# A change to a kernel

A Trainium2 kernel in Tile. Each change is traced through the code before it is run; then its result is given, and at the end why.

## The inputs

From the reference program:

~~~python
D_MODEL = 1024
BATCH = 1
SEQ = 1024
DEPTH = 1
DEC_BATCH = 8
DEC_SEQ = 1
PAST_LEN = 8192
PAGE_SIZE = 128
D_CONV = D_MODEL // 2
CONF_KERNEL = 31
N_HEADS = 8
HEAD_K = 128
HEAD_V = 128
QK_DIM = N_HEADS * HEAD_K
V_DIM = N_HEADS * HEAD_V
QKV_DIM = 2 * QK_DIM + V_DIM
SHORT_CONV = 4
CHUNK = 64
D_FF = 4 * D_MODEL
N_MOD = 6
EPS = 1e-6
IN_SIZES = (2 * D_CONV, QKV_DIM, V_DIM, N_HEADS, N_HEADS, D_MODEL, D_MODEL)
IN_OFFSETS = tuple(int(o) for o in np.cumsum(IN_SIZES)[:-1])
D_IN = int(sum(IN_SIZES))
kernel_name = 'hybrid_conformer_gdn_step'
_first_inputs = setup_inputs
_narrow_inputs = setup_inputs
~~~

The reference program's inputs, by name, type and shape:

~~~text
x_prompt: float32 [1, 1024, 1024]
x_sample: float32 [8, 1, 1024]
c_prompt: float32 [1, 1024]
c_sample: float32 [8, 1024]
state_conf_conv: float32 [1, 8, 30, 512]
state_qkv_conv: float32 [1, 8, 3, 3072]
state_delta: float32 [1, 8, 8, 128, 128]
w_ada: float32 [1, 1024, 6144]
b_ada: float32 [1, 6144]
norm1_w: float32 [1, 1024]
w_in: float32 [1, 1024, 7184]
conf_dw_w: float32 [1, 31, 512]
conf_dw_b: float32 [1, 512]
conf_ln_w: float32 [1, 512]
conf_ln_b: float32 [1, 512]
w_conf_out: float32 [1, 512, 1024]
gdn_conv_w: float32 [1, 4, 3072]
a_log: float32 [1, 8]
dt_bias: float32 [1, 8]
gdn_norm_w: float32 [1, 128]
w_gdn_out: float32 [1, 1024, 1024]
w_o: float32 [1, 1024, 1024]
norm2_w: float32 [1, 1024]
w_ff1: float32 [1, 1024, 4096]
w_ff2: float32 [1, 4096, 1024]
final_norm_w: float32 [1024]
~~~

## The kernel

This version passes the check below. Parts that the changes do not touch are left out, as marked.

~~~python
from contextlib import ExitStack
import heapq
import concourse.bass as bass
import concourse.tile as tile
from concourse import mybir
F32 = mybir.dt.float32
F32R = mybir.dt.float32r
AF = mybir.ActivationFunctionType
ALU = mybir.AluOpType
AX = mybir.AxisListType
PSUM = bass.MemoryType.PSUM
DRAM = bass.MemoryType.DRAM
D = 1024
S = 1024
B = 8
T = S + B
NG = T // 3
H = 8
C = 128
NC = S // C
DC = 512
KC = 31
DFF = 4096
EPS = 1e-6
SL = 1064
OFF = dict(u=0, ug=512, q=1024, k=2048, v=3072, z=4096, ba=5120, ga=5136, gb=6160)
def _tokens(side):
    out, grp = [], None
    for w in side.replace("(", " ( ").replace(")", " ) ").split():
        if w == "(":
            grp = []
        elif w == ")":
            out.append(grp)
            grp = None
        elif grp is not None:
            grp.append(w)
        else:
            out.append([w])
    return out
def _reshape(shape, pat, sizes):
    lhs, rhs = (_tokens(x) for x in pat.split("->"))
    dim = dict(sizes)
    for n, names in zip(shape, lhs):
        known, miss = 1, None
        for w in names:
            if w in dim:
                known *= dim[w]
# ... lines 48 to 58 left out
class Ref:
    def __init__(self, t, chain, box, shape):
        self.t, self.chain, self.box, self.shape = t, chain, box, shape
    def _ext(self, step, shape, box=None):
        return Ref(self.t, self.chain + (step,), box or self.box, shape)
    def __getitem__(self, idx):
        idx = idx if isinstance(idx, tuple) else (idx,)
        shape, box = [], []
        for i, n in enumerate(self.shape):
            x = idx[i] if i < len(idx) else slice(None)
            if isinstance(x, int):
                box.append((x, x + 1))
            else:
                a, b, _ = x.indices(n)
                shape.append(b - a)
                box.append((a, b))
        return self._ext(("[]", idx, {}), shape, None if self.chain else box)
    def rearrange(self, pat, **k):
        return self._ext(("rearrange", (pat,), k), _reshape(self.shape, pat, k))
    def bitcast(self, dt):
        return self._ext(("bitcast", (dt,), {}), self.shape)
    def unsqueeze(self, d):
        return self._ext(("unsqueeze", (d,), {}), self.shape[:d] + [1] + self.shape[d:])
    def to_broadcast(self, s):
        return self._ext(("to_broadcast", (s,), {}), list(s))
    def partition_broadcast(self, n):
        return self._ext(("partition_broadcast", (n,), {}), [n] + self.shape)
    def free(self):
        n = 1
        for x in self.shape[1:]:
            n *= x
        return n
    def real(self):
        ap = self.t.ap
        for name, a, k in self.chain:
            ap = ap[a] if name == "[]" else getattr(ap, name)(*a, **k)
        return ap
class Tile(Ref):
    def __init__(self, cls, shape, dtype, name):
        super().__init__(self, (), [(0, n) for n in shape], list(shape))
        self.cls, self.dtype, self.name = cls, dtype, name
        self.acc, self.left, self.ap, self.slot, self.end = [], 0, None, None, 0.0
class Op:
    __slots__ = ("alts", "prio", "idx", "tiles", "preds", "succs", "npred", "avail", "start", "eng", "fin", "table", "done")
ENG = ("PE", "ACT", "DVE", "POOL", "SP")
HOP = 0.2
TABLE = {AF.Exp: "exp", AF.Silu: "silu", AF.Tanh: "", AF.Sqrt: "sqrt"}
def _overlap(a, b):
    for (p, q), (r, s) in zip(a, b):
        if q <= r or s <= p:
            return False
    return True
class Plan:
    def __init__(self, tc, rings, caps):
        self.tc, self.nc = tc, tc.nc
        self.rings, self.caps = rings, caps
        self.ops, self.prio, self.grp = [], 0.0, None
        self.touch, self.after, self.last = (), (), None
        self.now = {e: 0.0 for e in ENG}
        self.slots = {r: {i: 0.0 for i in range(n)} for r, (_, n) in rings.items()}
        self.used = {}
        self.hw = {"PE": tc.nc.tensor, "ACT": tc.nc.scalar, "DVE": tc.nc.vector, "POOL": tc.nc.gpsimd, "SP": tc.nc.sync}
        self.dma = 0.0
        self.tab = None
        self.n = 0
        self.late = {}
    def tile(self, cls, shape, name, dtype=F32):
        return Tile(cls, shape, dtype, name)
    def cost(self, eng, m, args, kw, refs, out):
        if m == "dma_start":
            n = 4
            for x in next((r.shape for r in refs if r.t.cls != "dram"), [128, 768]):
                n *= x
            return n / 345e3
        if eng == "PE":
            if m == "transpose":
                return max(0.107, args[0].free() / 1200.0) if args[0].shape[0] > 32 else 0.03
            rhs, n = kw["rhs"], kw["rhs"].free()
            if rhs.t.dtype == F32R:
                return max(n / 2400.0 + 0.003, 0.06)
            k = kw["lhsT"].shape[0]
            return max(4 * n / 2400.0, 0.214) if k > 64 else (0.08 if k > 32 else 0.034)
        n = out.free()
        if m in ("tensor_reduce", "tensor_tensor_reduce"):
            n = max(r.free() for r in refs)
        if eng == "ACT":
            return 0.05 + n / 1130.0 + (0.13 if kw.get("accum_out") is not None else 0.0)
        if eng == "DVE":
            fast = m in ("tensor_scalar", "tensor_copy", "memset") and all(r.t.cls not in ("mm", "x", "s") for r in refs)
            if m == "reciprocal":
                return 0.1 + n * 5.0 / 960
            return 0.13 + n / (1920.0 if fast else 960.0)
        if m == "tensor_tensor" and ALU.pow in args:
            return 0.05 + 0.164 * n
        if m == "tensor_tensor":
            return 0.05 + n * 0.0022
        return 0.06 + n * 0.001 * (3.6 if m == "tensor_copy" and n < 512 else 1.0)
    def call(self, eng, m, args, kw):
        refs = [x for x in list(args) + list(kw.values()) if isinstance(x, Ref)]
        out = args[0] if args and isinstance(args[0], Ref) else kw.get("out")
        outs = [x for x in (out, kw.get("accum_out")) if isinstance(x, Ref)]
        return (m, args, kw), outs, refs, self.cost(eng, m, args, kw, refs, out), m
    def add(self, alts, reads, writes):
        op = Op()
        op.alts, op.prio, op.idx, op.done = alts, self.prio, self.n, False
        self.n += 1
        op.preds, op.succs, op.tiles, op.table = set(), [], [], None
# ... lines 166 to 171 left out
        for w, refs in ((False, reads), (True, writes)):
            for r in refs:
                for q, box, qw in r.t.acc:
                    if (w or qw) and q is not op and _overlap(box, r.box):
                        op.preds.add(q)
        for w, refs in ((False, reads), (True, writes)):
            for r in refs:
                if w:
                    r.t.acc = [x for x in r.t.acc if not all(c <= a and b <= d for (a, b), (c, d) in zip(x[1], r.box))]
                r.t.acc.append((op, r.box, w))
                if r.t not in seen:
# ... lines 183 to 190 left out
        self.touch = ()
        op.preds.update(self.after)
        self.after = ()
        self.last = op
        op.preds = [q for q in op.preds]
        self.ops.append(op)
        return op
    def rec(self, eng, m, args, kw):
        c, outs, refs, dur, _ = self.call(eng, m, args, kw)
        reads = [r for r in refs if not any(r is o for o in outs)]
        if self.grp is not None:
            g = self.grp
            g[0].append(c)
            g[1].extend(reads)
            g[2].extend(outs)
            g[3] += dur
            return None
        return self.add({eng: ([c], dur)}, reads, outs)
    def group(self, eng):
        plan = self
        class G:
            def __enter__(self):
                plan.grp = [[], [], [], 0.0]
            def __exit__(self, *a):
                g, plan.grp = plan.grp, None
                def uniq(refs):
                    res = {}
                    for r in refs:
                        res[(id(r.t), tuple(r.box))] = r
                    return list(res.values())
                plan.add({eng: (g[0], g[3])}, uniq(g[1]), uniq(g[2]))
        return G()
    def any(self, *calls):
        alts = {}
        for eng, m, args, kw in calls:
            c, outs, refs, dur, _ = self.call(eng, m, args, kw)
            alts[eng] = ([c], dur)
        return self.add(alts, [r for r in refs if not any(r is o for o in outs)], outs)
    def fits(self, op, t):
        need = {}
        for x in op.tiles:
            if x.slot is None and x.cls in self.caps:
                ring, cap = self.caps[x.cls]
                u = self.used.get(x.cls, 0) + need.get(x.cls, 0)
# ... lines 235 to 241 left out
        for r, k in byring.items():
            if sum(1 for f in self.slots[r].values() if f is not None and f <= t + 1e-9) < k:
                return False
        return True
    def place(self, op, t):
        for x in op.tiles:
            if x.slot is None:
                if x.cls in self.caps:
                    ring = self.caps[x.cls][0]
                    f, i = min((f, i) for i, f in self.slots[ring].items() if f is not None)
                    self.slots[ring][i] = None
                    x.slot = (ring, i)
                    self.used[x.cls] = self.used.get(x.cls, 0) + 1
                else:
                    x.slot = (x.cls, None)
    def run(self, name=""):
        ops, self.ops = self.ops, []
        for op in ops:
            op.preds = [q for q in op.preds]
            op.npred = sum(1 for q in op.preds if not q.done)
            for q in op.preds:
                if not q.done:
                    q.succs.append(op)
        cand = {e: [] for e in ENG}
        events = []
        seq = 0
        def ready(op):
            nonlocal seq
            op.avail = 0.0
            for q in op.preds:
                same = len(op.alts) == 1 and q.eng in op.alts and q.eng != "SP"
                op.avail = max(op.avail, q.fin + (0.0 if same else HOP))
            seq += 1
            heapq.heappush(events, (op.avail, seq, op))
        for op in ops:
            if op.npred == 0:
                ready(op)
        todo = len(ops)
        t = min(self.now.values())
        order = []
        while todo:
            while events and events[0][0] <= t + 1e-9:
                _, _, x = heapq.heappop(events)
                if isinstance(x, Op):
                    for e in x.alts:
                        cand[e].append(x)
            placed = False
            for e in ENG:
                if self.now[e] > t + 1e-9:
                    continue
                best, key = None, None
                dead = False
                for x in cand[e]:
                    if x.done:
                        dead = True
                        continue
                    k = x.prio
                    if e == "ACT" and x.table and self.tab and x.table != self.tab:
                        k += self.switch
                    k = (k, x.idx)
                    if (key is None or k < key) and self.fits(x, t):
                        if len(x.alts) > 1:
                            mine = t + x.alts[e][1]
                            if any(max(self.now[o], t) + x.alts[o][1] < mine - 1e-9 for o in x.alts if o != e):
                                continue
                        best, key = x, k
# ... lines 308 to 314 left out
                calls, dur = op.alts[e]
                op.eng, op.start, op.done = e, t, True
                if e == "ACT" and op.table and op.table != self.tab:
                    self.tab = op.table
                    dur += 1.28
                if calls[0][0] == "dma_start":
                    self.now[e] = t + (0.1 if e != "SP" else 0.5)
                    self.dma = max(self.dma, t + 0.6) + dur
                    op.fin = self.dma + 1.4
                else:
                    self.now[e] = op.fin = t + dur
                order.append(op)
                todo -= 1
                placed = True
                for x in op.tiles:
                    x.left -= 1
                    x.end = max(x.end, op.fin)
                    if x.left == 0 and x.slot[1] is not None:
                        self.slots[x.slot[0]][x.slot[1]] = x.end + HOP
                        seq += 1
                        heapq.heappush(events, (x.end + HOP, seq, x))
                        self.used[x.cls] -= 1
                for s in op.succs:
# ... lines 338 to 344 left out
            if not nxt:
                stuck = [(x.idx, x.prio, [(y.name, y.cls) for y in x.tiles if y.slot is None]) for e in ENG for x in cand[e]][:12]
                live = {}
                for x in ops:
                    if not x.done:
                        for y in x.tiles:
                            if y.slot is not None and y.left > 0 and y.cls in ("x", "mm", "s", "Tc", "w"):
                                live.setdefault((y.cls, y.name, id(y)), []).append(
                                    (x.idx, x.prio, list(x.alts), [c[0] for c in list(x.alts.values())[0][0]][:1], [(q.idx) for q in x.preds if not q.done], [(z.name, z.cls) for z in x.tiles if z.slot is None]))
                for k, v in live.items():
                    print(k, v[:2])
# ... lines 356 to 358 left out
        for op in sorted(order, key=lambda o: (o.start, o.idx)):
            for x in op.tiles:
                if x.ap is None:
                    ring, i = x.slot
                    pool = self.late.get((ring, i)) or (self.rings[ring][0] if i is not None else self.pools[ring])
                    x.ap = pool.tile(x.shape, x.dtype, name=x.name, tag=f"{ring}_{i}" if i is not None else f"{x.name}_{id(x)}", bufs=1)
# ... lines 365 to 369 left out
    def __init__(self, plan, name):
        self._p, self._n = plan, name
    def __getattr__(self, m):
        return lambda *a, **k: self._p.rec(self._n, m, a, k)
def hybrid(tc, I, O, stop=99):
    nc = tc.nc
    with ExitStack() as ctx:
        ctx.enter_context(tc.manual_schedule())
        def pool(name, space=None, st=ctx, **k):
            if space is not None:
                k["space"] = space
            return st.enter_context(tc.tile_pool(name=name, bufs=1, **k))
# ... lines 382 to 396 left out
        plan = Plan(tc, rings, caps)
        plan.pools = {"const": cst, "dram": dr}
        plan.switch = 60.0
        V, A, P, TE, SP = (Eng(plan, e) for e in ("DVE", "ACT", "POOL", "PE", "SP"))
        tl = plan.tile
        def const(shape, name, dt=F32):
            return tl("const", shape, name, dt)
        def bank(cls, name):
            return tl(cls, [128, 512], name)
        def copy(out, in_, engs=("ACT", "DVE")):
            plan.any(*[(e, "copy" if e == "ACT" else "tensor_copy", (out, in_), {}) for e in engs])
        def sub(out, a, b, engs=("POOL", "DVE")):
            plan.any(*[(e, "tensor_tensor", (out, a, b, ALU.subtract), {}) for e in engs])
        def f32(r):
            return r.bitcast(F32)
# ... lines 412 to 459 left out
        def ada_round(r):
            ps = bank("x", "ada")
            for k in range(8):
                for j in range(4):
                    wk = tl("raw", [128, 512], "wk")
                    SP.dma_start(wk, I["w_ada"][0, k * 128:(k + 1) * 128, r * 2048 + j * 512:r * 2048 + j * 512 + 512])
                    TE.matmul(ps[32 * j:32 * j + 32, :], lhsT=cT[:, k, :], rhs=wk, start=(k == 0), stop=(k == 7),
                              tile_position=(0, 32 * j))
            mo = tl("one", [128, 512], "mo")
            copy(mo, ps)
            ps2 = bank("x", "adaT")
            for c in range(4):
                TE.transpose(ps2[:, c * 128:(c + 1) * 128], mo[:, c * 128:(c + 1) * 128], ident)
            V.tensor_tensor(
                modT[:, 16 * r:16 * r + 16, :].rearrange("p (j c) b -> p j c b", c=4),
                ps2.rearrange("p (c j b) -> p j c b", c=4, j=4)[:, :, :, 0:9],
                bada[:, 16 * r:16 * r + 16].rearrange("p (j c) -> p j c", c=4).unsqueeze(3).to_broadcast([128, 4, 4, 9]),
                ALU.add)
# ... lines 478 to 518 left out
        plan.prio = 1
        for i in range(9):
            residual_T(i)
        plan.prio = 0
# ... lines 523 to 533 left out
        chain = [None]
        def wload(W, col, kt, dest=(), n=128, after=(), ahead=False):
            hi = tl("w", [128, kt, n], "whi", F32R)
            lo = tl("w", [128, kt, n], "wlo", F32R)
            step = 512 // n
            for k0 in range(0, kt, step):
                raw = tl("raw", [128, step, n], "raw")
                if k0 == 0:
                    plan.touch, plan.after = tuple(dest) + (() if ahead else (hi, lo)), tuple(after)
                else:
                    plan.after = (load,)
                SP.dma_start(raw, W[k0 * 128:(k0 + step) * 128, col:col + n].rearrange("(k p) n -> p k n", p=128))
                load = plan.last
                if k0 == 0:
                    plan.touch = (hi, lo)
                else:
                    plan.after = (split,)
                copy(hi[:, k0:k0 + step], raw, ("ACT",))
                split = plan.last
                sub(lo[:, k0:k0 + step], raw, f32(hi[:, k0:k0 + step]), ("POOL",))
            return hi, lo
        def mm(hi, lo, kt, xs, evac, M=128):
            for n in range(3):
                ps = bank("mm", "mm")
                first = None
                for k in range(kt):
                    xh, xl = xs(k)
                    with plan.group("PE"):
                        for i, (a, b) in enumerate(((hi, xh), (hi, xl), (lo, xh))):
                            TE.matmul(ps[0:M, 0:NG], lhsT=a[:, k, 0:M], rhs=b[:, n * NG:(n + 1) * NG],
                                      start=(k == 0 and i == 0), stop=(k == kt - 1 and i == 2))
                    first = first or plan.last
                    if n == 0 and k == 0:
                        chain[0] = plan.last
                plan.first = first
                evac(slice(n * NG, (n + 1) * NG), ps[0:M, 0:NG], n)
        def hx(k):
            return Hh[k], Hl[k]
# ... lines 572 to 577 left out
        V.tensor_tensor(bl, wba, f32(bh), ALU.subtract)
        bat = tl("gt", [128, T], "bat")
        mm(bh, bl, 8, hx, lambda ns, ps, n: V.tensor_copy(bat[0:16, ns], ps), M=16)
        pb = bank("x", "baT")
        for n in range(9):
# ... lines 583 to 593 left out
        V.tensor_scalar(beta, beta, 1.0, None, op0=ALU.add)
# ... lines 595 to 602 left out
        V.tensor_scalar(zz, ex, 2.0, None, op0=ALU.add)
# ... lines 604 to 609 left out
        V.scalar_tensor_tensor(ex, ex, 1.0, zz, op0=ALU.add, op1=ALU.mult)
        V.tensor_scalar(xa, xa, 0.0, None, op0=ALU.max)
        V.scalar_tensor_tensor(xa, ex, 2.0, xa, op0=ALU.mult, op1=ALU.add)
        eal = const([128, 8], "eal")
# ... lines 614 to 624 left out
        TE.transpose(pb[0:72, 0:128], gc.rearrange("p h n -> p (h n)"), ident)
        gTs = tl("one", [72, 128], "gTs")
        V.tensor_copy(gTs, pb[0:72, 0:128])
        scrG = tl("dram", [72, 128], "scrG")
        SP.dma_start(scrG, gTs)
        glb = tl("one", [128, 8, 9], "glb")
        SP.dma_start(glb, scrG[:, 127:128].rearrange("a o -> (a o)").partition_broadcast(128).rearrange("p (h n) -> p h n", n=9))
        egl = const([128, 8, 9], "egl")
        edec = const([128, 8, 9], "edec")
        A.activation(egl, glb, AF.Exp)
        V.tensor_tensor(edec, glb, gc, ALU.subtract)
        A.activation(edec, edec, AF.Exp)
        sab = const([8, 2, 8], "sab")
        A.activation(sab[:, 0, :], xa[0:8, :, 8], AF.Exp)
        V.tensor_copy(sab[:, 1, :], beta[0:8, :, 8])
        scrS = tl("dram", [8, 16], "scrS")
        SP.dma_start(scrS, sab.rearrange("b a h -> b (a h)"))
        abB = const([128, 8, 2, 8], "abB")
        SP.dma_start(abB, scrS.rearrange("b c -> (b c)").partition_broadcast(128).rearrange("p (b a h) -> p b a h", b=8, a=2))
        pk = const([128, 24, 11], "pk")
        spl = {c: [tl("dram", [128, T], f"sp_{c}{i}") for i in range(8)] for c in ("z", "ga", "gb")}
        aD = [tl("dram", [128, T], f"aD{i}") for i in range(4)]
        oTd = [tl("dram", [128, S], f"oTd{h}") for h in range(8)]
        Ub = [const([128, 4, 128], f"U{i}") for i in range(2)]
        for t in Ub:
            P.memset(t, 0.0)
        pk_last = [None]
        def qkv_tile(m, c, i):
            raw = tl("rawq", [128, SL], "rawq")
            hi, lo = wload(w_in, OFF[c] + 128 * i, 8, (raw,))
            P.memset(raw[:, 0:3], 0.0)
            mm(hi, lo, 8, hx, lambda ns, ps, n: copy(raw[:, 3 + ns.start:3 + ns.stop], ps, ("ACT",)))
            P.tensor_copy(pk[:, m, :], raw[:, S:S + 11])
            pk_last[0] = plan.last
            out = tl("qkv", [128, S], "qkv" + c)
            V.tensor_scalar(out, raw[:, 0:S], gcw[:, 0, m:m + 1], None, op0=ALU.mult)
            for j in range(1, 4):
                V.scalar_tensor_tensor(out, raw[:, j:j + S], gcw[:, j, m:m + 1], out, op0=ALU.mult, op1=ALU.add)
            A.activation(out, out, AF.Silu)
            return out
        NU = 4
        Sst = {}
        def tok_T(src, o, *dest):
            pb = bank("x", "tT")
            plan.touch = dest
            with plan.group("PE"):
                for j in range(4):
                    TE.transpose(pb[:, j * 128:(j + 1) * 128], src[:, o + j * 128:o + (j + 1) * 128], ident)
            return pb
        def u4(name):
            return tl(name, [128, 512], name)
        def r4(ap):
            return ap.rearrange("p (n c) -> p n c", c=128)
        def unit(h, hf, qT, kT, vT):
            o0 = hf * 512
            c0 = 4 * hf
            U = Ub[hf]
            Gb = u4("Gb")
# ... lines 683 to 710 left out
            for n2 in range(2):
                pbt = bank("x", "kq")
                plan.touch = (Am, att)
                pb = pbt.rearrange("p (n a c) -> p n a c", n=2, a=2)
                with plan.group("PE"):
                    for j in range(2):
                        cs = slice((2 * n2 + j) * 128, (2 * n2 + j + 1) * 128)
# ... lines 718 to 750 left out
            def flat(t):
                return t.rearrange("p u j -> p (u j)")
            Tt = tl("Tt", [128, NU, 32], "Tt")
            V.transpose(flat(Tt), flat(T32))
            W = NU * 32
# ... lines 756 to 799 left out
            W = NU * 64
# ... lines 801 to 805 left out
            pb = bank("s", "k64b")
            with plan.group("PE"):
                for n in range(NU):
                    TE.matmul(pb[64:128, n * 64:n * 64 + 64], lhsT=A4[0:64, n, 64:128], rhs=Ut[0:64, n * 64:n * 64 + 64],
                              start=True, stop=True, tile_position=(0, 64))
            copy(Ut[64:128], pb[64:128, 0:W])
            pb = bank("s", "k128")
            with plan.group("PE"):
                for n in range(NU):
                    TE.matmul(pb[0:64, n * 64:n * 64 + 64], lhsT=Ut[64:128, n * 64:n * 64 + 64], rhs=U[64:128, n, 64:128],
# ... lines 816 to 819 left out
            S_ = Sst.get(h)
            for n in range(4):
                cs = slice(n * 128, (n + 1) * 128)
                cn = c0 + n
                if S_ is None:
                    R = vtok[:, cs]
                else:
                    pw = bank("s", "pw")[:, 0:128]
                    TE.matmul(pw, lhsT=khT[:, cs], rhs=S_, start=True, stop=True)
                    R = tl("R", [128, 128], "R")
# ... lines 830 to 848 left out
                S_ = Sn
            Sst[h] = S_
            if hf == 1:
                SP.dma_start(O["new_delta_prompt"][0, 0, h], S_)
            sq = tl("s8", [128, 4], "sq")
# ... lines 854 to 863 left out
        def gate(c, i):
            func, scl = (AF.Silu, 1.0) if c == "z" else (AF.Tanh, 0.5)
            gt = tl("gt", [128, T], "gt")
            hi, lo = wload(w_in, OFF[c] + 128 * i, 8, (gt,))
            mm(hi, lo, 8, hx, lambda ns, ps, n: A.activation(gt[:, ns], ps, func, scale=scl))
            SP.dma_start(spl[c][i], gt)
        plan.prio = 60
        csr = tl("cs", [128, 2, 512], "csr")
        SP.dma_start(csr[0:120], I["state_conf_conv"][0].rearrange("(a b) t c -> (b t) a c", a=2))
        cstT = tl("cs", [128, 4, 8, 30], "cstT")
        for ip in range(2):
            pb = bank("x", "csT")
            for i in range(2):
                for a in range(2):
                    TE.transpose(pb[:, i * 240 + a * 120:i * 240 + a * 120 + 120],
                                 csr[0:120, a, (2 * ip + i) * 128:(2 * ip + i + 1) * 128], ident[0:120, 0:120])
            copy(cstT[:, 2 * ip:2 * ip + 2], pb[:, 0:480].rearrange("p (i b t) -> p i b t", i=2, b=8))
        for i in range(4):
            V.tensor_tensor(cstT[:, i], cstT[:, i], cdw[:, 0:30, i].unsqueeze(1).to_broadcast([128, 8, 30]), ALU.mult)
        csS = const([128, 4, 8], "csS")
        V.tensor_reduce(csS, cstT, axis=AX.X, op=ALU.add)
        V.tensor_scalar(cdw, cdw, 0.5, None, op0=ALU.mult)
        av_op = [None]
        def conformer(i):
            sg = tl("gt", [128, T], "sg")
            hi, lo = wload(w_in, OFF["ug"] + 128 * i, 8, (sg,))
            mm(hi, lo, 8, hx, lambda ns, ps, n: A.activation(sg[:, ns], ps, AF.Tanh, scale=0.5))
            gl = tl("glu", [128, SL], "glu")
            hi, lo = wload(w_in, OFF["u"] + 128 * i, 8, (gl,))
            P.memset(gl[:, 0:KC - 1], 0.0)
            mm(hi, lo, 8, hx, lambda ns, ps, n: V.scalar_tensor_tensor(
                gl[:, 30 + ns.start:30 + ns.stop], sg[:, ns], 1.0, ps, op0=ALU.add, op1=ALU.mult))
            pb = bank("x", "cfT")
            TE.transpose(pb[0:38, 0:128], gl[:, S:S + 38], ident)
            cfo = tl("cfo", [38, 128], "cfo")
            A.mul(cfo, pb[0:38, 0:128], 0.5)
            SP.dma_start(O["new_conf_prompt"][0, 0, :, i * 128:(i + 1) * 128], cfo[0:30])
            SP.dma_start(O["new_conf_sample"][0, :, 29, i * 128:(i + 1) * 128], cfo[30:38])
            plan.prio = 1800
            av = tl("av", [128, T], "av")
            V.tensor_scalar(av[:, 0:S], gl[:, 0:S], cdw[:, 0, i:i + 1], dwb[:, i:i + 1], op0=ALU.mult, op1=ALU.add)
            for j in range(1, KC):
                V.scalar_tensor_tensor(av[:, 0:S], gl[:, j:j + S], cdw[:, j, i:i + 1], av[:, 0:S],
                                       op0=ALU.mult, op1=ALU.add)
            cs1 = tl("s8", [128, 8], "cs1")
            V.scalar_tensor_tensor(cs1, gl[:, S + 30:T + 30], cdw[:, 30, i:i + 1], csS[:, i, :], op0=ALU.mult, op1=ALU.add)
            V.tensor_scalar(av[:, S:T], cs1, dwb[:, i:i + 1], None, op0=ALU.add)
            SP.dma_start(aD[i], av)
            av_op[0] = plan.last
        plan.prio = 3000
        SP.dma_start(O["new_conf_sample"][0, :, 0:29, :], I["state_conf_conv"][0, :, 1:30, :])
        SP.dma_start(O["new_qkv_sample"][0, :, 0:2, :], I["state_qkv_conv"][0, :, 1:3, :])
        for h in range(H):
            plan.prio = 100 * h + 10
            cur = [qkv_tile(b + h, c, h) for b, c in ((8, "k"), (0, "q"), (16, "v"))]
            plan.prio = 100 * h + 20
            for hf in range(2):
                unit(h, hf, cur[1], cur[0], cur[2])
            if h % 2 == 0:
                plan.prio = 100 * h + 115
                conformer(h // 2)
        plan.prio = 2000
        for i in range(8):
            gate("z", i)
        for i in range(8):
            gate("gb", i)
        for i in range(8):
            gate("ga", i)
        h_op, h_mm = chain[0], plan.first
        plan.prio = 1500
        plan.after = (pk_last[0],)
        qst = tl("cs", [128, 24, 8, 3], "qst")
        for g3 in range(3):
            qr = tl("s0", [128, 1024], "qr")
            plan.after = (pk_last[0],)
            SP.dma_start(qr[0:24], I["state_qkv_conv"][0, :, :, g3 * 1024:(g3 + 1) * 1024].rearrange("b j c -> (b j) c"))
            pb = bank("x", "qsT")
            for m in range(8):
                TE.transpose(pb[:, m * 24:m * 24 + 24], qr[0:24, m * 128:(m + 1) * 128], ident[0:24, 0:24])
            copy(qst[:, 8 * g3:8 * g3 + 8], pb[:, 0:192].rearrange("p (m b j) -> p m b j", m=8, b=8))
        for g3 in range(3):
            qo = tl("s0", [128, 1024], "qo")
            for hf in range(2):
                pb = bank("x", "qoT")
                with plan.group("PE"):
                    for m in range(4):
                        TE.transpose(pb[0:11, m * 128:(m + 1) * 128], pk[:, g3 * 8 + hf * 4 + m, :], ident)
                copy(qo[0:11, hf * 512:(hf + 1) * 512], pb[0:11])
            SP.dma_start(O["new_qkv_prompt"][0, 0, :, g3 * 1024:(g3 + 1) * 1024], qo[0:3])
            SP.dma_start(O["new_qkv_sample"][0, :, 2, g3 * 1024:(g3 + 1) * 1024], qo[3:11])
        sc = tl("one", [128, 24, 8], "sc")
# ... lines 955 to 969 left out
        V.tensor_scalar(kq[:, :, :, 1], sc[:, 0:8].rearrange("p h b -> p b h"), 128.0 ** -0.5, None, op0=ALU.mult)
        kq_op = plan.last
        kqp = tl("one", [128, 8, 8], "kqp")
        V.tensor_tensor(kqp, kq[:, :, :, 0], kq[:, :, :, 1], ALU.mult)
# ... lines 974 to 978 left out
        for b in range(8):
            s0 = tl("s0", [128, 8, 128], "s0")
            plan.after = (kq_op,)
            SP.dma_start(s0, I["state_delta"][0, b].rearrange("h k v -> k h v"))
            for h in range(8):
# ... lines 984 to 1000 left out
        V.reciprocal(dof, dof)
        V.tensor_tensor(oS, oS, dot, ALU.mult)
        oTs = const([128, 8, 8], "oTs")
        V.tensor_scalar(oTs, oS.rearrange("p b h -> p h b"), gnw, None, op0=ALU.mult)
        pb = bank("x", "vrT")
        TE.transpose(pb[0:64, 0:128], vnT.rearrange("p b h -> p (b h)"), ident)
        vrow = tl("one", [64, 128], "vrow")
        V.tensor_copy(vrow, pb[0:64, 0:128])
        scrV = tl("dram", [64, 128], "scrV")
        SP.dma_start(scrV, vrow)
        vr_op = plan.last
        for b in range(8):
            s0 = tl("s0", [128, 8, 128], "s0b")
            plan.after = (vr_op,)
            SP.dma_start(s0, I["state_delta"][0, b].rearrange("h k v -> k h v"))
            vb = tl("cs", [128, 8, 128], "vb")
            SP.dma_start(vb, scrV[8 * b:8 * b + 8, :].partition_broadcast(128))
            for h in range(8):
                A.activation(vb[:, h, :], vb[:, h, :], AF.Copy, scale=kq[:, b, h, 0:1])
                V.scalar_tensor_tensor(s0[:, h, :], s0[:, h, :], al[:, b, h:h + 1], vb[:, h, :], op0=ALU.mult, op1=ALU.add)
            SP.dma_start(O["new_delta_sample"][0, b].rearrange("h k v -> k h v"), s0)
        plan.prio = 1900
        rB = tl("gt", [128, T], "rB")
        avs = [tl("avl", [128, T], f"avl{i}") for i in range(4)]
        for i in range(4):
            plan.after = (av_op[0],)
            SP.dma_start(avs[i], aD[i])
        for n in range(3):
            ns = slice(n * NG, (n + 1) * NG)
            pmean = bank("x", "pmean")
            for i in range(4):
                TE.matmul(pmean[:, 0:NG], lhsT=onesD, rhs=avs[i][:, ns], start=(i == 0), stop=(i == 3))
            pvar = bank("s", "pvar")
            for i in range(4):
                V.tensor_tensor(avs[i][:, ns], avs[i][:, ns], pmean[:, 0:NG], ALU.subtract)
                sqv = tl("sq", [128, NG], "sqv")
                A.activation(sqv, avs[i][:, ns], AF.Square)
                TE.matmul(pvar[:, 0:NG], lhsT=onesD, rhs=sqv, start=(i == 0), stop=(i == 3))
            A.activation(rB[:, ns], pvar[:, 0:NG], AF.Sqrt, bias=epst)
            V.reciprocal(rB[:, ns], rB[:, ns])
        Ah = [tl("a", [128, T], f"a_hi{i}", F32R) for i in range(4)]
        Al = [tl("a", [128, T], f"a_lo{i}", F32R) for i in range(4)]
        for i in range(4):
            V.tensor_tensor(avs[i], avs[i], rB, ALU.mult)
            A.activation(avs[i], avs[i], AF.Silu, bias=lnb[:, i:i + 1], scale=lnw[:, i:i + 1])
            copy(Ah[i], avs[i])
            sub(Al[i], avs[i], f32(Ah[i]))
        plan.prio = 2100
        ada_round(1)
        ada_round(2)
        plan.prio = 2400
        tD = [tl("dram", [128, T], f"tD{m}") for m in range(8)]
        w_c = I["w_conf_out"][0]
        for m in range(8):
            sa = tl("gt", [128, T], "sa")
            hi, lo = wload(w_c, m * 128, 4, (sa,), after=(chain[0],) if m else (h_op,))
            SP.dma_start(sa, spl["ga"][m])
            mm(hi, lo, 4, lambda k: (Ah[k], Al[k]),
               lambda ns, ps, n: V.scalar_tensor_tensor(sa[:, ns], sa[:, ns], 1.0, ps, op0=ALU.add, op1=ALU.mult))
            SP.dma_start(tD[m], sa)
        plan.prio = 2500
        Oh = [tl("o", [128, T], f"o_hi{k}", F32R) for k in range(8)]
        Ol = [tl("o", [128, T], f"o_lo{k}", F32R) for k in range(8)]
        for h in range(8):
            for n in range(3):
                ns = slice(n * NG, (n + 1) * NG)
                e = NG if n < 2 else NG - 8
                of, zt = tl("tmp", [128, NG], "of"), tl("tmp", [128, NG], "zt")
                plan.touch, plan.after = (Oh[h], Ol[h], zt), (h_mm,)
                SP.dma_start(of[:, 0:e], oTd[h][:, n * NG:n * NG + e])
                plan.after = (plan.last,)
                SP.dma_start(zt, spl["z"][h][:, ns])
                if n == 2:
                    V.tensor_copy(of[:, e:NG], oTs[:, h, :])
                plan.any(*[(g, "tensor_tensor", (of, of, zt, ALU.mult), {}) for g in ("POOL", "DVE")])
                copy(Oh[h][:, ns], of)
                sub(Ol[h][:, ns], of, f32(Oh[h][:, ns]))
        plan.prio = 2600
        Gh = [tl("g", [128, T], f"g_hi{k}", F32R) for k in range(8)]
        Gl = [tl("g", [128, T], f"g_lo{k}", F32R) for k in range(8)]
        w_g = I["w_gdn_out"][0]
        for m in range(8):
            hi, lo = wload(w_g, m * 128, 8, after=(chain[0],))
            def ev(ns, ps, n):
                sb, tt = tl("tmp", [128, NG], "sb"), tl("tmp", [128, NG], "tt")
                plan.touch, plan.after = (tt,), (plan.first,)
                SP.dma_start(sb, spl["gb"][m][:, ns])
                plan.after = (plan.first,)
                SP.dma_start(tt, tD[m][:, ns])
                V.scalar_tensor_tensor(sb, sb, 1.0, ps, op0=ALU.add, op1=ALU.mult)
                V.tensor_tensor(tt, tt, sb, ALU.add)
                copy(Gh[m][:, ns], tt)
                sub(Gl[m][:, ns], tt, f32(Gh[m][:, ns]))
            mm(hi, lo, 8, lambda k: (Oh[k], Ol[k]), ev)
        plan.prio = 2700
        V.tensor_scalar(modT[:, 16:24, :], modT[:, 16:24, :], 0.5, None, op0=ALU.mult)
        x1 = [tl("x1", [128, T], f"x1_{m}") for m in range(8)]
        sqa = tl("gt", [128, T], "sqa")
        w_o = I["w_o"][0]
        def gated(dst, base, gate, ns, n, ps, m):
            e = NG if n < 2 else NG - 8
            V.scalar_tensor_tensor(dst[:, n * NG:n * NG + e], ps[:, 0:e], modT[:, gate + m, 0:1],
                                   base[:, 0:e], op0=ALU.mult, op1=ALU.add)
            if n == 2:
                gs = tl("s8b", [128, 8], "gs")
                V.tensor_tensor(gs, ps[:, e:NG], modT[:, gate + m, 1:9], ALU.mult)
                V.tensor_tensor(dst[:, S:T], gs, base[:, e:NG], ALU.add)
        rings["s8b"], caps["s8b"] = (cst, 4), ("s8b", 4)
        plan.slots["s8b"] = {i: 0.0 for i in range(4)}
        for m in range(8):
            hi, lo = wload(w_o, m * 128, 8, after=(chain[0],))
            def ev(ns, ps, n):
                xr = tl("tmp", [128, NG], "xr")
                plan.after = (plan.first,)
                SP.dma_start(xr, xTd[:, m, ns])
                gated(x1[m], xr, 16, ns, n, ps, m)
                if m == 0:
                    A.activation(sqa[:, ns], x1[m][:, ns], AF.Square)
                else:
                    sq = tl("sq", [128, NG], "sq")
                    A.activation(sq, x1[m][:, ns], AF.Square)
                    plan.any(*[(g, "tensor_tensor", (sqa[:, ns], sqa[:, ns], sq, ALU.add), {}) for g in ("POOL", "DVE")])
            mm(hi, lo, 8, lambda k: (Gh[k], Gl[k]), ev)
        s2 = const([128, 8, 9], "s2")
        V.scalar_tensor_tensor(s2, modT[:, 32:40, :], 1.0, n2w.unsqueeze(2).to_broadcast([128, 8, 9]),
                               op0=ALU.add, op1=ALU.mult)
        H2h = [tl("h2", [128, T], f"h2_hi{k}", F32R) for k in range(8)]
        H2l = [tl("h2", [128, T], f"h2_lo{k}", F32R) for k in range(8)]
        rB2 = tl("gt", [128, T], "rB2")
        for n in range(3):
            ns = slice(n * NG, (n + 1) * NG)
            pb = bank("x", "ss2")
            TE.matmul(pb[:, 0:NG], lhsT=ones, rhs=sqa[:, ns], start=True, stop=True)
            A.activation(rB2[:, ns], pb[:, 0:NG], AF.Sqrt, bias=epst, scale=1.0 / D)
            V.reciprocal(rB2[:, ns], rB2[:, ns])
            e = NG if n < 2 else NG - 8
            for k in range(8):
                uu = tl("tmp", [128, NG], "uu")
                plan.any(*[(g, "tensor_tensor", (uu, x1[k][:, ns], rB2[:, ns], ALU.mult), {}) for g in ("POOL", "DVE")])
                if n == 2:
                    V.tensor_tensor(uu[:, e:NG], uu[:, e:NG], s2[:, k, 1:9], ALU.mult)
                    V.tensor_tensor(uu[:, e:NG], uu[:, e:NG], modT[:, 24 + k, 1:9], ALU.add)
                V.tensor_scalar(uu[:, 0:e], uu[:, 0:e], s2[:, k, 0:1], modT[:, 24 + k, 0:1], op0=ALU.mult, op1=ALU.add)
                copy(H2h[k][:, ns], uu)
# ... lines 1145 to 1151 left out
        NX = 3
# ... lines 1153 to 1155 left out
        if stop <= 5:
            return
        plan.prio = 5000
        w_1, w_2 = I["w_ff1"][0], I["w_ff2"][0]
        NGR = DFF // 512
        for g in range(NGR):
            fh, fl = [], []
            for j in range(4):
                fh.append(tl("f", [128, T], "f_hi", F32R))
                fl.append(tl("f", [128, T], "f_lo", F32R))
                hi, lo = wload(w_1, g * 512 + j * 128, 8, (fh[-1], fl[-1]), after=(chain[0],) if g or j else (), ahead=True)
                def ev(ns, ps, n):
                    r_ = tl("tmp", [128, NG], "r_")
                    A.activation(r_, ps, AF.Relu)
                    A.activation(fh[j][:, ns], r_, AF.Square)
                    V.tensor_tensor(r_, r_, r_, ALU.mult)
                    sub(fl[j][:, ns], r_, f32(fh[j][:, ns]))
                mm(hi, lo, 8, lambda k: (H2h[k], H2l[k]), ev)
            for mp in range(4):
                hi, lo = wload(w_2[g * 512:g * 512 + 512, :], mp * 256, 4, (), 256, (chain[0],), ahead=True)
                for mj in range(2):
                    m = 2 * mp + mj
                    def ev(ns, ps, n):
                        gated(x1[m], x1[m][:, ns], 40, ns, n, ps, m)
                    mm(hi[:, :, mj * 128:mj * 128 + 128], lo[:, :, mj * 128:mj * 128 + 128], 4,
# ... lines 1181 to 1207 left out
_INS = ['x_prompt', 'x_sample', 'c_prompt', 'c_sample', 'state_conf_conv', 'state_qkv_conv', 'state_delta',
# ... lines 1209 to 1211 left out
_OUTS = [('y_prompt', (1, 1024, 1024)), ('y_sample', (8, 1, 1024)), ('new_conf_prompt', (1, 1, 30, 512)),
# ... lines 1213 to 1228 left out
def kernel(**inputs):
# ... lines 1230 to 1235 left out
    I = {n: nc.dram_tensor(n, a.shape, mybir.dt.from_np(a.dtype), kind="ExternalInput").ap() for n, a in arrays.items()}
    O = {n: nc.dram_tensor(n, s, F32, kind="ExternalOutput").ap() for n, s in _OUTS}
# ... lines 1238 to 1242 left out
~~~

## The check

Each version is built for the chip and then run in the instruction-level simulator with its race detector on. The run must end, and the outputs must be finite and agree with the reference within bounds. A version can fail by a data race, a semaphore race, a deadlock, NaN or inf, wrong values, a read of memory that it has not written, or a refusal by the build. The simulator fills memory that was never written with NaN and refuses most reads of bytes that still belong to an earlier tile. Tile gives a tile its slot at its first write; tiles of one tag take their slots in the order in which the code first writes them, while other ready work may be reordered; a deadlock over slots is found when the kernel is built.

## Change 1, to the kernel above

~~~diff
--- before.py
+++ after.py
@@ -23,6 +23,8 @@
 DFF = 4096
 EPS = 1e-6
 SL = 1064
+CONVP = 2100
+CONVH = (6, 1)
 OFF = dict(u=0, ug=512, q=1024, k=2048, v=3072, z=4096, ba=5120, ga=5136, gb=6160)
 def _tokens(side):
     out, grp = [], None
@@ -102,6 +104,7 @@
     __slots__ = ("alts", "prio", "idx", "tiles", "preds", "succs", "npred", "avail", "start", "eng", "fin", "table", "done")
 ENG = ("PE", "ACT", "DVE", "POOL", "SP")
 HOP = 0.2
+SAME = 0.06
 TABLE = {AF.Exp: "exp", AF.Silu: "silu", AF.Tanh: "", AF.Sqrt: "sqrt"}
 def _overlap(a, b):
     for (p, q), (r, s) in zip(a, b):
@@ -270,7 +273,7 @@
             op.avail = 0.0
             for q in op.preds:
                 same = len(op.alts) == 1 and q.eng in op.alts and q.eng != "SP"
-                op.avail = max(op.avail, q.fin + (0.0 if same else HOP))
+                op.avail = max(op.avail, q.fin + (SAME if same and q.eng != "PE" else 0.0 if same else HOP))
             seq += 1
             heapq.heappush(events, (op.avail, seq, op))
         for op in ops:
@@ -643,6 +646,7 @@
         SP.dma_start(abB, scrS.rearrange("b c -> (b c)").partition_broadcast(128).rearrange("p (b a h) -> p b a h", b=8, a=2))
         pk = const([128, 24, 11], "pk")
         spl = {c: [tl("dram", [128, T], f"sp_{c}{i}") for i in range(8)] for c in ("z", "ga", "gb")}
+        glD = [tl("dram", [128, SL], f"glD{i}") for i in range(4)]
         aD = [tl("dram", [128, T], f"aD{i}") for i in range(4)]
         oTd = [tl("dram", [128, S], f"oTd{h}") for h in range(8)]
         Ub = [const([128, 4, 128], f"U{i}") for i in range(2)]
@@ -884,6 +888,7 @@
         V.tensor_reduce(csS, cstT, axis=AX.X, op=ALU.add)
         V.tensor_scalar(cdw, cdw, 0.5, None, op0=ALU.mult)
         av_op = [None]
+        conv_after = ()
         def conformer(i):
             sg = tl("gt", [128, T], "sg")
             hi, lo = wload(w_in, OFF["ug"] + 128 * i, 8, (sg,))
@@ -899,7 +904,11 @@
             A.mul(cfo, pb[0:38, 0:128], 0.5)
             SP.dma_start(O["new_conf_prompt"][0, 0, :, i * 128:(i + 1) * 128], cfo[0:30])
             SP.dma_start(O["new_conf_sample"][0, :, 29, i * 128:(i + 1) * 128], cfo[30:38])
-            plan.prio = 1800
+            SP.dma_start(glD[i][:, 0:T + 30], gl[:, 0:T + 30])
+        def conf_conv(i):
+            gl = tl("glu", [128, SL], "gl")
+            plan.after = conv_after
+            SP.dma_start(gl[:, 0:T + 30], glD[i][:, 0:T + 30])
             av = tl("av", [128, T], "av")
             V.tensor_scalar(av[:, 0:S], gl[:, 0:S], cdw[:, 0, i:i + 1], dwb[:, i:i + 1], op0=ALU.mult, op1=ALU.add)
             for j in range(1, KC):
@@ -919,6 +928,8 @@
             plan.prio = 100 * h + 20
             for hf in range(2):
                 unit(h, hf, cur[1], cur[0], cur[2])
+                if (h, hf) == CONVH:
+                    conv_after = (plan.last,)
             if h % 2 == 0:
                 plan.prio = 100 * h + 115
                 conformer(h // 2)
@@ -930,6 +941,9 @@
         for i in range(8):
             gate("ga", i)
         h_op, h_mm = chain[0], plan.first
+        plan.prio = CONVP
+        for i in range(4):
+            conf_conv(i)
         plan.prio = 1500
         plan.after = (pk_last[0],)
         qst = tl("cs", [128, 24, 8, 3], "qst")
@@ -1019,7 +1033,7 @@
                 A.activation(vb[:, h, :], vb[:, h, :], AF.Copy, scale=kq[:, b, h, 0:1])
                 V.scalar_tensor_tensor(s0[:, h, :], s0[:, h, :], al[:, b, h:h + 1], vb[:, h, :], op0=ALU.mult, op1=ALU.add)
             SP.dma_start(O["new_delta_sample"][0, b].rearrange("h k v -> k h v"), s0)
-        plan.prio = 1900
+        plan.prio = 2300
         rB = tl("gt", [128, T], "rB")
         avs = [tl("avl", [128, T], f"avl{i}") for i in range(4)]
         for i in range(4):
@@ -1050,15 +1064,6 @@
         ada_round(2)
         plan.prio = 2400
         tD = [tl("dram", [128, T], f"tD{m}") for m in range(8)]
-        w_c = I["w_conf_out"][0]
-        for m in range(8):
-            sa = tl("gt", [128, T], "sa")
-            hi, lo = wload(w_c, m * 128, 4, (sa,), after=(chain[0],) if m else (h_op,))
-            SP.dma_start(sa, spl["ga"][m])
-            mm(hi, lo, 4, lambda k: (Ah[k], Al[k]),
-               lambda ns, ps, n: V.scalar_tensor_tensor(sa[:, ns], sa[:, ns], 1.0, ps, op0=ALU.add, op1=ALU.mult))
-            SP.dma_start(tD[m], sa)
-        plan.prio = 2500
         Oh = [tl("o", [128, T], f"o_hi{k}", F32R) for k in range(8)]
         Ol = [tl("o", [128, T], f"o_lo{k}", F32R) for k in range(8)]
         for h in range(8):
@@ -1075,23 +1080,34 @@
                 plan.any(*[(g, "tensor_tensor", (of, of, zt, ALU.mult), {}) for g in ("POOL", "DVE")])
                 copy(Oh[h][:, ns], of)
                 sub(Ol[h][:, ns], of, f32(Oh[h][:, ns]))
-        plan.prio = 2600
-        Gh = [tl("g", [128, T], f"g_hi{k}", F32R) for k in range(8)]
-        Gl = [tl("g", [128, T], f"g_lo{k}", F32R) for k in range(8)]
+        plan.prio = 2500
         w_g = I["w_gdn_out"][0]
         for m in range(8):
             hi, lo = wload(w_g, m * 128, 8, after=(chain[0],))
             def ev(ns, ps, n):
-                sb, tt = tl("tmp", [128, NG], "sb"), tl("tmp", [128, NG], "tt")
+                sb = tl("tmp", [128, NG], "sb")
+                plan.after = (plan.first,)
+                SP.dma_start(sb, spl["gb"][m][:, ns])
+                V.scalar_tensor_tensor(sb, sb, 1.0, ps, op0=ALU.add, op1=ALU.mult)
+                SP.dma_start(tD[m][:, ns], sb)
+            mm(hi, lo, 8, lambda k: (Oh[k], Ol[k]), ev)
+        plan.prio = 2600
+        w_c = I["w_conf_out"][0]
+        Gh = [tl("g", [128, T], f"g_hi{k}", F32R) for k in range(8)]
+        Gl = [tl("g", [128, T], f"g_lo{k}", F32R) for k in range(8)]
+        for m in range(8):
+            hi, lo = wload(w_c, m * 128, 4, after=(chain[0],))
+            def ev(ns, ps, n):
+                sa, tt = tl("tmp", [128, NG], "sa"), tl("tmp", [128, NG], "tt")
                 plan.touch, plan.after = (tt,), (plan.first,)
-                SP.dma_start(sb, spl["gb"][m][:, ns])
+                SP.dma_start(sa, spl["ga"][m][:, ns])
                 plan.after = (plan.first,)
                 SP.dma_start(tt, tD[m][:, ns])
-                V.scalar_tensor_tensor(sb, sb, 1.0, ps, op0=ALU.add, op1=ALU.mult)
-                V.tensor_tensor(tt, tt, sb, ALU.add)
+                V.scalar_tensor_tensor(sa, sa, 1.0, ps, op0=ALU.add, op1=ALU.mult)
+                V.tensor_tensor(tt, tt, sa, ALU.add)
                 copy(Gh[m][:, ns], tt)
                 sub(Gl[m][:, ns], tt, f32(Gh[m][:, ns]))
-            mm(hi, lo, 8, lambda k: (Oh[k], Ol[k]), ev)
+            mm(hi, lo, 4, lambda k: (Ah[k], Al[k]), ev)
         plan.prio = 2700
         V.tensor_scalar(modT[:, 16:24, :], modT[:, 16:24, :], 0.5, None, op0=ALU.mult)
         x1 = [tl("x1", [128, T], f"x1_{m}") for m in range(8)]
~~~

### Trace

1. Hunks in order.
- Constants `CONVP = 2100`, `CONVH = (6, 1)`.
- `SAME = 0.06`, added to the modelled ready time of same-engine successors except on PE and SP.
- New DRAM tiles `glD[0..3]`, [128, 1064].
- `conv_after = ()` in `hybrid`.
- `conformer` ends by storing `gl[:, 0:T+30]` to `glD[i]`; the convolution moves to `conf_conv`, which reloads into a new "glu" tile.
- `conv_after` is set after `unit(6, 1)`.
- `conf_conv(0..3)` is recorded after the gates at prio 2100.
- Layer-norm prio 1900 becomes 2300.
- The `w_c` loop with the whole-row "gt" tile `sa` is removed; the `Oh`/`Ol` block now has prio 2400.
- The `w_g` loop writes `tD[m]`; a new `w_c` loop reads `tD[m]` and writes `Gh`, `Gl`.

2. Does `SAME` remove an ordering? It only raises `op.avail`. `op.preds` and `op.npred` are untouched, so emission still follows dependencies; the order and slot choices shift.

3. Does the store to `glD` read unwritten bytes of `gl`? T + 30 = 1062. `P.memset(gl[:, 0:KC - 1], 0.0)` covers columns 0:30. With NG = 344 the evacuations write `30 + ns`: 30:374, 374:718, 718:1062. Columns 1062:1064 are never written, and the slice `0:T + 30` stops before them. The store's box overlaps all four writes, so `add` makes them predecessors.

4. Does `conf_conv` read outside the reload? The load writes 0:1062. Tap j = 0 reads 0:1024, j = 15 reads 15:1039, j = 30 reads 30:1054, and `gl[:, S + 30:T + 30]` is 1054:1062. All lie inside. `glD[i]` is written in `conformer(i)` at h = 0, 2, 4, 6, all recorded before `conf_conv`, with the same box, so the load depends on the store. The Trainium skill (DMA: Bandwidth & Descriptors) states that sharing a queue does not order two DMAs; the order comes from the tracked DRAM tile, made by `pool.tile` like `aD`. Both are plain fp32 copies on SP, which is legal.

5. Does `conf_conv` see the updated `conv_after`? The assignment `conv_after = (plan.last,)` stands in `hybrid`'s own body, and `conf_conv` reads it as a closure variable after the head loop, so it holds the last op of `unit(6, 1)`. `plan.after` is consumed by the next op, the `gl` load; `tl` records no op. `av_op[0]` ends as the `aD[3]` store, recorded before the layer-norm loads use it. `cdw` is halved and `csS` formed before either function is called.

6. Is the arithmetic unchanged? Before: tD = (tanh(ga/2) + 1)·conf, G = tD + (tanh(gb/2) + 1)·gdn. After: `tD[m][:, ns]` = (sb + 1)·ps from `w_g` with `Oh`/`Ol`, kt = 8; then tt = tD + (sa + 1)·ps from `w_c` with `Ah`/`Al`, kt = 4. The two fp32 terms are only swapped in the add. `wload(w_c, m * 128, 4)` has step = 4 and one trip k0 = 0 over rows 0:512; columns run 0:128 for m = 0 to 896:1024 for m = 7. Each `ev` runs inside `mm` while `m` is current. `tD[m]` is written as 0:344, 344:688, 688:1032 and read with identical slices later in recording order. Values match.

7. Are the new operands legal? `V.scalar_tensor_tensor(sa, sa, 1.0, ps, ...)` has one PSUM input, one SBUF input and an SBUF output, all from partition 0. The Trainium skill (PSUM — Partial Sum Buffer) allows VectorE one tensor input from PSUM. `sb`, `sa` and `tt` are each wholly written by a DMA of 344 columns before the first read.

8. Which waits left with the removed block? `after=(h_op,)` for m = 0 held the first output weight load behind the last gate's first matmul. `mm` and `chain[0]` are not touched between the gates and the `w_g` loop in the printed lines: `conf_conv`, `ada_round` and the `Oh` block do not call `mm`. So for m = 0 of `w_g`, `chain[0]` equals `h_op`, and that wait survives. The new `w_c` m = 0 load waits for the first matmul of `w_g` m = 7. The `dest=(sa,)` reservation goes with the tile, which eases "gt".

9. Can "tmp" slots be taken early and starve the `Oh` block? The `sb` load waits on `plan.first`, the k = 0 group of its own n. That group needs only `Oh[0]`, while `Oh[1..7]` still need pairs `of`, `zt`. Early holders are limited by the "mm" banks: one `sb` per open bank, against two tiles per bank in the old `ev`. The `Oh` block's prio 2400 beats 2500. Pressure there is lower than before. In the new `w_c` loop `plan.touch = (tt,)` takes both tiles together, and the `tD` data they need is produced without "g" slots.

10. Can the new lifetimes close a slot cycle? Before, `Ah`/`Al` were dead before `Gh`/`Gl` were written, and `Oh`/`Ol` were live with them. Now `Ah`, `Al` are live with `Gh`, `Gl`, while `Oh`, `Ol` die as the `w_g` loop ends. Live [128, T] tiles during the `w_g` loop: 16 "o" plus up to 8 "a". During the `w_c` loop: 8 "a" plus up to 16 "g". The old peak was 16 "o" plus up to 16 "g". In count the demand falls. A cycle needs a particular sharing, for example `Oh[7]` needing a slot held by `Ah`, which is now freed only after `w_g`. The classes "a", "o", "g", "glu", "av" and "avl" map to rings in lines 382 to 396, and `fits`, `run` and lines 1145 to 1155 are partly left out; this cannot be settled from the printed lines.

11. Can the "glu" class lock? Each `conformer` tile is now freed after its store and the `cfT` transpose, earlier than before. `conformer(3)` has prio 715 and reserves `gl` through `wload`'s `dest`; a `conf_conv` load may take a slot after `unit(6, 1)`. With `conf_conv(0)` holding it, its release needs only an "av" slot and VectorE, not `conformer(3)`. `conf_conv(3)` cannot be a candidate before its `glD[3]` store is placed, since `ready` is called at `npred == 0`. The `avs` loads wait for the `aD[3]` store, so "avl" takes nothing early. No cycle shows within these classes.

12. Space. The new tiles on chip use existing ring classes; `glD` goes to the DRAM pool. The rings have fixed slot counts, the reloaded `gl` has the old shape [128, 1064], and `sa` shrinks to the "tmp" shape [128, 344]. No growth in SBUF or PSUM is printed.

13. Weighing. No fault follows from the printed lines: reads are covered, values are equal, operands are legal. The riskiest new access is the round trip through `glD`, where columns 1062:1064 were never written; it is closed by `SP.dma_start(glD[i][:, 0:T + 30], gl[:, 0:T + 30])` and the matching slice on reload. The possible fault is a planner or build deadlock over ring slots from the changed lifetimes of "a", "o" and "g" and the new priorities, which depends on unprinted ring sizes; the printed peak demand falls. The forecast is that this version passes, with a slot deadlock as the main alternative.

Verdict before the run: it passes the check (chance of passing: 75 in 100).

### Result

The version passed the check.

## Why change 1 passed

A near version read memory that it had not written, or went out of bounds:

~~~text
RuntimeError: Attempt to read data for sbuf tensor glu_99 (id: 18) accessed memory that's partially uninitialized
~~~

From that version to this one:

~~~diff
--- before.py
+++ after.py
@@ -905,9 +905,9 @@
             SP.dma_start(O["new_conf_prompt"][0, 0, :, i * 128:(i + 1) * 128], cfo[0:30])
             SP.dma_start(O["new_conf_sample"][0, :, 29, i * 128:(i + 1) * 128], cfo[30:38])
-            SP.dma_start(glD[i], gl)
+            SP.dma_start(glD[i][:, 0:T + 30], gl[:, 0:T + 30])
         def conf_conv(i):
             gl = tl("glu", [128, SL], "gl")
             plan.after = conv_after
-            SP.dma_start(gl, glD[i])
+            SP.dma_start(gl[:, 0:T + 30], glD[i][:, 0:T + 30])
             av = tl("av", [128, T], "av")
             V.tensor_scalar(av[:, 0:S], gl[:, 0:S], cdw[:, 0, i:i + 1], dwb[:, i:i + 1], op0=ALU.mult, op1=ALU.add)
~~~

The weak point is the new round trip of the GLU tile through `glD`. The tile `gl` is [128, SL] with SL = 1064, but only 1062 columns are ever written. `P.memset(gl[:, 0:KC - 1], 0.0)` covers 0:30, and the three evacuations into `gl[:, 30 + ns.start:30 + ns.stop]` cover 30:374, 374:718 and 718:1062 (NG = 344).

The near version stored the whole tile with `SP.dma_start(glD[i], gl)`, which reads columns 1062:1064. Its message names `glu_99` as "partially uninitialized", and `"glu"` is the name of the tile in `conformer`, while the reloaded tile is named `"gl"`, so the store is the read that failed. The deciding rule comes from that message: a DMA whose source in SBUF covers unwritten bytes is refused, used or not.

This version keeps it right with `SP.dma_start(glD[i][:, 0:T + 30], gl[:, 0:T + 30])`, T + 30 = 1062, and the same slice on the reload. The original kernel had the same two unwritten columns and was protected because its furthest reads, `gl[:, S:S + 38]` and `gl[:, S + 30:T + 30]`, end at 1062. No tap of the convolution uses those columns, so the near version's fault likely would not change values on a chip (not run).

The trace in hindsight. The forecast was right. Step 3 decided it, finding columns 1062:1064 unwritten and the slice `0:T + 30` stopping before them; step 4 closed the reload. Two steps overstate, without effect on the verdict. Step 11 says the release of the reloaded `gl` needs only an "av" slot and VectorE, but the read of `gl[:, S + 30:T + 30]` writes `cs1`, which also needs an "s8" slot. Step 9 says the k = 0 group needs only `Oh[0]`, but it also reads `Ol[0]`. Steps 10 and 12 rested on the left-out ring sizes and `fits`, step 8 held only for the printed lines, and step 11 assumed an "av" slot comes free. The result settles step 10's doubt: this schedule built and ran with no slot deadlock.

To carry over. When a change spills an SBUF tile to DRAM and reloads it, add up the columns that are written before the store and compare them with the tile's allocated width; a padded tile must be copied by the written slice, on the store and on the reload, or have its padding written before the store.
